# A change to a kernel

A Trainium2 kernel in Tile. Each change is traced through the code before it is run; then its result is given, and at the end why.

## The inputs

From the reference program:

~~~python
D_MODEL = 1024
BATCH = 1
SEQ = 512
DEPTH = 2
HEAD_DIM = 64
H_A = 8
KV_RANK = 128
H_IDX = 8
D_IDX = 64
TOPK_MAX = 256
H_B = 8
Q_BLOCK = 128
N_BUCKETS = 32
T5_MAX_DIST = 128
G_C = 8
CHUNK = 128
C_WIDTH = G_C * HEAD_DIM
G_D = 8
D_WIDTH = G_D * HEAD_DIM
CONV_W = 3
D_FF = 2816
N_EVEN = (DEPTH + 1) // 2
N_ODD = DEPTH // 2
ALPHA = (2.0 * DEPTH) ** 0.25
BETA = (8.0 * DEPTH) ** -0.25
LN_EPS = 1e-5
EVEN_WIDTHS = (H_A * HEAD_DIM, KV_RANK, H_IDX * D_IDX, D_IDX, H_IDX,
               H_B * HEAD_DIM, H_B * HEAD_DIM, H_B * HEAD_DIM, H_B)
ODD_WIDTHS = (C_WIDTH, C_WIDTH, D_WIDTH, D_WIDTH, D_WIDTH)
EVEN_PROJ = sum(EVEN_WIDTHS)
ODD_PROJ = sum(ODD_WIDTHS)
EVEN_MIX = H_A * HEAD_DIM + H_B * HEAD_DIM
ODD_MIX = C_WIDTH + D_WIDTH
kernel_name = "hybrid_dsa_fox_gmlp_shortconv_trunk"
_drawn_inputs = setup_inputs
def setup_inputs(seed: int = 0) -> dict:
    key = jax.random.key(seed)
    ks = jax.random.split(key, 18)
    def nrm(k, shape, scale):
        return jax.random.normal(k, shape, jnp.float32) * scale
    return {
        "x": nrm(ks[0], (BATCH, SEQ, D_MODEL), 1.0),
        "ln_g": 1.0 + nrm(ks[1], (DEPTH, 2, D_MODEL), 0.02),
        "ln_b": nrm(ks[2], (DEPTH, 2, D_MODEL), 0.02),
        "rel_bias": nrm(ks[3], (N_BUCKETS, H_A), 0.5),
        "ev_w_in": nrm(ks[4], (N_EVEN, D_MODEL, EVEN_PROJ), D_MODEL ** -0.5),
        "ev_w_uk": nrm(ks[5], (N_EVEN, H_A, KV_RANK, HEAD_DIM), KV_RANK ** -0.5),
        "ev_w_uv": nrm(ks[6], (N_EVEN, H_A, KV_RANK, HEAD_DIM), KV_RANK ** -0.5),
        "ev_b_f": jax.random.uniform(ks[7], (N_EVEN, H_B), jnp.float32, 1.0, 4.0),
        "ev_w_o": nrm(ks[8], (N_EVEN, EVEN_MIX, D_MODEL), BETA * EVEN_MIX ** -0.5),
        "od_w_in": nrm(ks[9], (N_ODD, D_MODEL, ODD_PROJ), D_MODEL ** -0.5),
        "od_sgu_g": 1.0 + nrm(ks[10], (N_ODD, G_C, HEAD_DIM), 0.02),
        "od_sgu_w": nrm(ks[11], (N_ODD, G_C, CHUNK, CHUNK), CHUNK ** -0.5),
        "od_sgu_b": 1.0 + nrm(ks[12], (N_ODD, G_C, CHUNK), 0.1),
        "od_conv_w": nrm(ks[13], (N_ODD, CONV_W, D_WIDTH), CONV_W ** -0.5),
        "od_w_o": nrm(ks[14], (N_ODD, ODD_MIX, D_MODEL), BETA * ODD_MIX ** -0.5),
        "ffn_w_up": nrm(ks[15], (DEPTH, D_MODEL, 2 * D_FF), D_MODEL ** -0.5),
        "ffn_conv_w": nrm(ks[16], (DEPTH, CONV_W, 2 * D_FF), CONV_W ** -0.5),
        "ffn_w_down": nrm(ks[17], (DEPTH, D_FF, D_MODEL), BETA * D_FF ** -0.5),
    }
def setup_inputs(seed=0):
    import zlib
    import numpy as np
    out = dict(_drawn_inputs(seed))
    spreads = {}
    factors = {'rel_bias': 3.304, 'od_sgu_g': 8.0, 'od_sgu_b': 3.646}
    for name, (base, spread) in spreads.items():
        noise = np.random.default_rng([zlib.crc32(name.encode()), seed]).standard_normal(out[name].shape)
        drawn = base * np.exp(spread * noise) if base else spread * noise
        out[name] = __import__('jax').numpy.asarray(drawn.astype(out[name].dtype))
    for name, factor in factors.items():
        out[name] = (out[name] * factor).astype(out[name].dtype)
    return out
~~~

## The kernel

This version passes the check below.

~~~python
import math
from contextlib import ExitStack
import numpy as np
import concourse.bass as bass
import concourse.tile as tile
from concourse import mybir
F32 = mybir.dt.float32
FR = mybir.dt.float32r
AF = mybir.ActivationFunctionType
ALU = mybir.AluOpType
PSUM = bass.MemoryType.PSUM
AFTER = mybir.DependencyInfo(mybir.DependencyClass.NoSync, mybir.DependencyReason.DATA)
S = 512
D = 1024
NCH = 4
HD = 64
NH = 8
TOPK = 128
FF = 2816
NFF = FF // 128
ALPHA = float(4.0 ** 0.25)
EPS = 1e-5
BIG = 1e30
TAIL = 4
SEQ = "L4BT2SDV3"
POOL_CUT = tuple(range(12, 23)) + (97, 98, 99)
S1, S2, S3, S4 = 4, 3, 1, 2
WARM, WARM2 = 7, 5
def _f(ap):
    return ap.bitcast(F32)
dve = [None]
class Stream:
    def __init__(self, nc, src, raw, parts, ahead):
        self.nc, self.src, self.raw, self.parts = nc, src, raw, parts
        self.n = src.shape[0]
        self.ahead = ahead
        self.got = {}
        self.pending = {}
        self.loaded = 0
        self.split_to = 0
        self.hooks = {}
        self.big = {}
        self.on_pool = ()
    def load_to(self, n):
        while self.loaded < min(n, self.n):
            t = self.raw.tile([128, 1024], F32, name="raw")
            self.nc.sync.dma_start(t, self.src[self.loaded])
            self.pending[self.loaded] = t
            self.loaded += 1
    def _split(self, i):
        nc = self.nc
        self.load_to(i + 1)
        t = self.pending.pop(i)
        if i in self.hooks:
            self.hooks.pop(i)(t)
        if i in self.big:
            q = self.big.pop(i)()
            hi, lo = (q[:, 2 * j:2 * j + 2].rearrange("p a b -> p (a b)") for j in range(2))
        else:
            hi = self.parts.tile([128, 1024], FR, name="whi")
            lo = self.parts.tile([128, 1024], FR, name="wlo")
        nc.scalar.copy(hi, t)
        if i in self.on_pool:
            nc.gpsimd.tensor_tensor(out=lo, in0=t, in1=_f(hi), op=ALU.subtract)
        else:
            dve[0] = nc.vector.tensor_tensor(out=lo, in0=t, in1=_f(hi), op=ALU.subtract)
        self.got[i] = (hi, lo)
    def ready(self, n):
        while self.split_to < min(n, self.n):
            self._split(self.split_to)
            self.split_to += 1
    def get(self, i):
        while self.split_to < min(i + 1 + self.ahead, self.n):
            self._split(self.split_to)
            self.split_to += 1
        return self.got.pop(i)
def _body(ctx, tc, A):
    nc = tc.nc
    E = ctx.enter_context
    cst = E(tc.tile_pool(name="cst", bufs=1))
    quads = E(tc.tile_pool(name="quads", bufs=13))
    rawp = E(tc.tile_pool(name="rawp", bufs=3))
    wp = E(tc.tile_pool(name="wp", bufs=3))
    tmp = E(tc.tile_pool(name="tmp", bufs=8))
    sm = E(tc.tile_pool(name="sm", bufs=4))
    dr = E(tc.tile_pool(name="dr", bufs=1, space=bass.MemoryType.DRAM))
    ps5 = E(tc.tile_pool(name="ps5", bufs=5, space=PSUM))
    ps3 = ExitStack()
    tri = ps3.enter_context(tc.tile_pool(name="tri", bufs=1, space=PSUM))
    more = []
    turnus = [0]
    def bank():
        turnus[0] += 1
        pool = more[0] if more and turnus[0] % 8 >= 5 else ps5
        return pool.tile([128, 512], F32, name="bank")
    def temp():
        return tmp.tile([128, 512], F32, name="temp")
    def quad(dt=FR):
        return quads.tile([128, 4, 512], dt, name="quad")
    ws = Stream(nc, A["ws"], rawp, wp, 2)
    ws.on_pool = POOL_CUT
    base = [0]
    def unit():
        i = base[0]
        base[0] += 1
        return ws.get(i)
    FIRST = 2
    misc = quad()
    xq = [[quad(), quad()], [quad(), quad()]]
    nc.vector.memset(_f(misc[:, 0]), 0.0)
    w0 = [(rawp.tile([128, 1024], F32, name="raw"), wp.tile([128, 1024], FR, name="whi"),
           wp.tile([128, 1024], FR, name="wlo")) for _ in range(FIRST)]
    def load_w(u, hf):
        c = slice(hf * 512, hf * 512 + 512)
        raw, hi, lo = (t[:, c] for t in w0[u])
        nc.sync.dma_start(raw, A["ws"][u][:, c])
        nc.scalar.copy(hi, raw)
        nc.vector.tensor_tensor(out=lo, in0=raw, in1=_f(hi), op=ALU.subtract)
    def load_x(k):
        r = temp()
        nc.sync.dma_start(r, A["xT"][:, k])
        hi, lo = xq[0][k // 4][:, k % 4], xq[1][k // 4][:, k % 4]
        nc.scalar.copy(hi, r)
        nc.vector.tensor_tensor(out=lo, in0=r, in1=_f(hi), op=ALU.subtract)
    load_w(0, 0)
    load_x(0)
    load_w(1, 0)
    for k in (1, 2, 3):
        load_x(k)
    load_w(0, 1)
    load_x(4)
    load_w(1, 1)
    for k in (5, 6, 7):
        load_x(k)
    ws.loaded = ws.split_to = base[0] = FIRST
    ident = cst.tile([128, 128], F32)
    nc.gpsimd.memset(ident, 1.0)
    nc.gpsimd.affine_select(out=ident, in_=ident, pattern=[[-1, 128]], compare_op=ALU.is_equal,
                            fill=0.0, base=0, channel_multiplier=1)
    mhalf = cst.tile([128, 1], F32)
    nc.vector.memset(mhalf, -0.5)
    mhalf8 = cst.tile([128, 8], F32)
    nc.vector.memset(mhalf8, -0.5)
    bf = cst.tile([128, 1], F32)
    nc.gpsimd.dma_start(bf[64:72], A["b_f"])
    def mm3(out, a, b, first, last):
        nc.tensor.matmul(out, a[0], b[0], start=first, stop=False)
        nc.tensor.matmul(out, a[0], b[1], start=False, stop=False)
        return nc.tensor.matmul(out, a[1], b[0], start=False, stop=last)
    def mms(out, a, b, first, last):
        for i, (u, v) in enumerate(((a[0], b[0]), (a[0], b[1]), (a[1], b[0]))):
            nc.tensor.matmul(out, u, v, start=first and i == 0, stop=last and i == 2)
            yield
    def both(*runs):
        runs = list(runs)
        while runs:
            for r in list(runs):
                if next(r, "end") == "end":
                    runs.remove(r)
    def xk(xt, k, a=0, b=S):
        return xt[0][k // 4][:, k % 4, a:b], xt[1][k // 4][:, k % 4, a:b]
    def wk(w, a, b):
        return w[0][:, a:b], w[1][:, a:b]
    def half(w, xt, p, a, b):
        for k in range(8):
            m = mm3(p[:, a:b], wk(w, k * 128, k * 128 + 128), xk(xt, k, a, b), k == 0, k == 7)
        return m
    def proj(w, xt):
        p = bank()
        half(w, xt, p, 0, S)
        return p
    def proj_steps(w, xt, p):
        for k in range(8):
            yield from mms(p, wk(w, k * 128, k * 128 + 128), xk(xt, k), k == 0, k == 7)
    last_mm = [None]
    def proj_t(us, xt, n):
        p = bank()
        for k in range(8):
            o = (k % 2) * 512
            last_mm[0] = mm3(p, xk(xt, k, n * 128, n * 128 + 128), wk(us[k // 2], o, o + 512), k == 0, k == 7)
        return p
    def cut2(hi, lo, p, scale=1.0):
        if scale == 1.0:
            nc.scalar.copy(hi, p)
            dve[0] = nc.vector.tensor_tensor(out=lo, in0=p, in1=_f(hi), op=ALU.subtract)
        else:
            nc.scalar.mul(hi, p, scale)
            dve[0] = nc.vector.scalar_tensor_tensor(out=lo, in0=p, scalar=scale, in1=_f(hi),
                                           op0=ALU.mult, op1=ALU.subtract)
    def load_gb(l, i):
        q = quad(F32)
        for s, src in enumerate((A["ln_g"], A["ln_b"])):
            nc.gpsimd.dma_start(q[:, 2 * s:2 * s + 2].rearrange("p a b -> p (a b)"),
                                src[l, i].partition_broadcast(128))
        return [q[:, j] for j in range(4)]
    def load_res(src, n):
        r = []
        for hf in range(2):
            t = temp()
            nc.gpsimd.dma_start(t, src[n * 128:n * 128 + 128, hf * 512:hf * 512 + 512])
            r.append(t)
        return r
    def ln_chunk(n, ph, res, gb, dst):
        st = sm.tile([128, 2, 6], F32, name="st")
        mv = sm.tile([128, 2], F32, name="mv")
        ve = sm.tile([128, 1], F32, name="ve")
        rs = sm.tile([128, 1], F32, name="rs")
        for hf in range(2):
            nc.vector.scalar_tensor_tensor(out=res[hf], in0=res[hf], scalar=ALPHA, in1=ph[hf],
                                           op0=ALU.mult, op1=ALU.add)
            nc.vector.bn_stats(st[:, hf], res[hf])
        nc.vector.bn_aggr(mv, st)
        nc.vector.tensor_scalar(ve, mv[:, 1:2], EPS, None, op0=ALU.add)
        nc.gpsimd.tensor_tensor(out=rs, in0=ve, in1=mhalf, op=ALU.pow)
        for hf in range(2):
            r = res[hf]
            nc.vector.scalar_tensor_tensor(out=r, in0=r, scalar=mv[:, 0:1], in1=gb[hf],
                                           op0=ALU.subtract, op1=ALU.mult)
            if n < NCH - 1:
                nc.scalar.mul(r, r, rs)
                nc.gpsimd.tensor_tensor(out=r, in0=r, in1=gb[2 + hf], op=ALU.add)
            else:
                nc.vector.scalar_tensor_tensor(out=r, in0=r, scalar=rs, in1=gb[2 + hf],
                                               op0=ALU.mult, op1=ALU.add)
            nc.sync.dma_start(dst[n * 128:n * 128 + 128, hf * 512:hf * 512 + 512], r)
    def ln_turn(n, res, xt, after):
        for hf in range(2):
            r = res[hf]
            p = bank()
            for j in range(4):
                t = nc.tensor.transpose(p[:, j * 128:j * 128 + 128], r[:, j * 128:j * 128 + 128], ident)
                if j == 0 and after is not None:
                    tc.add_manual_dep(t.ins, after.ins.name, AFTER, reason="behind the products that hide the norm")
            c = slice(n * 128, n * 128 + 128)
            cut2(xt[0][hf][:, :, c], xt[1][hf][:, :, c], p.rearrange("p (a b) -> p a b", a=4))
    def out_ln(lhs, nk, res_src, l, i, dst, nbig, last=False, begun=None):
        head = nk - TAIL
        if begun is None:
            pb = [[None, None] for _ in range(NCH)]
            for hf in range(2):
                for n in range(NCH):
                    pb[n][hf] = bank()
            for k in range(head, nk + (0 if last else nbig)):
                ws.big[base[0] + k] = quad
            for k in range(head):
                w = unit()
                for hf in range(2):
                    for n in range(NCH):
                        mm3(pb[n][hf], lhs(k, n), wk(w, hf * 512, hf * 512 + 512), k == 0, False)
        else:
            pb, run = begun
        us = [unit() for _ in range(TAIL)]
        gb = load_gb(l, i)
        xt = None if last else [[quad(), quad()], [quad(), quad()]]
        rs = []
        for n in range(NCH):
            rs.append(load_res(res_src, n))
            while begun is not None and pb[min(n + 1, NCH - 1)][1] is None and next(run, "end") != "end":
                pass
            for hf in range(2):
                for k in range(head, nk):
                    m = mm3(pb[n][hf], lhs(k, n), wk(us[k - head], hf * 512, hf * 512 + 512),
                            k == 0, k == nk - 1)
                if not last and hf == 0 and n >= 2:
                    ln_turn(n - 2, rs[n - 2], xt, m)
            ln_chunk(n, pb[n], rs[n], gb, dst)
            if not last:
                ws.ready(base[0] + n + 1)
        late = None if last else [lambda m, n=n: ln_turn(n, rs[n], xt, m) for n in (2, 3)]
        return xt, late
    def ffn(l, xt, late, res_src, dst, last):
        cw = fcw[l]
        with tc.tile_pool(name=f"ffx{l}", bufs=2) as fx:
            hq = []
            def conv(p, j):
                t = temp()
                nc.scalar.mul(t, p, cw[:, j, 2:3])
                nc.vector.scalar_tensor_tensor(out=t[:, 1:], in0=p[:, :S - 1], scalar=cw[:, j, 1:2], in1=t[:, 1:],
                                               op0=ALU.mult, op1=ALU.add)
                nc.vector.scalar_tensor_tensor(out=t[:, 2:], in0=p[:, :S - 2], scalar=cw[:, j, 0:1], in1=t[:, 2:],
                                               op0=ALU.mult, op1=ALU.add)
                return t
            for i in range(NFF):
                if i % 2 == 0:
                    hq.append(quad() if len(hq) < 9 else fx.tile([128, 4, 512], FR, name="quadx"))
                q = hq[-1]
                if i < 2:
                    if i == 0:
                        first = []
                        for j in range(4):
                            w = unit()
                            p = bank()
                            m = half(w, xt, p, 0, 256)
                            first.append((w, p))
                            if j % 2 == 1:
                                late[j // 2](m)
                        for w, p in first:
                            half(w, xt, p, 256, 512)
                    pg, pv = first[2 * i][1], first[2 * i + 1][1]
                else:
                    pg = proj(unit(), xt)
                    pv = proj(unit(), xt)
                tg = conv(pg, i)
                nc.scalar.activation(tg, tg, AF.Silu)
                tv = conv(pv, NFF + i)
                nc.vector.tensor_tensor(out=tv, in0=tg, in1=tv, op=ALU.mult)
                hi, lo = q[:, i % 2], q[:, 2 + i % 2]
                nc.scalar.copy(hi, tv)
                nc.vector.tensor_tensor(out=lo, in0=tv, in1=_f(hi), op=ALU.subtract)
            def lhs(k, n):
                c = slice(n * 128, n * 128 + 128)
                return hq[k // 2][:, k % 2, c], hq[k // 2][:, 2 + k % 2, c]
            return out_ln(lhs, NFF, res_src, l, 1, dst, 4, last)
    x1 = dr.tile([S, D], F32, name="x1")
    x2 = dr.tile([S, D], F32, name="x2")
    x3 = dr.tile([S, D], F32, name="x3")
    with ExitStack() as m0:
        M = m0.enter_context
        mc = M(tc.tile_pool(name="mc", bufs=1))
        dp = M(tc.tile_pool(name="dp", bufs=3))
        ptp = M(tc.tile_pool(name="ptp", bufs=2))
        OFF = [0, 128, 384, 768]
        oh = temp()
        nc.gpsimd.dma_start(oh[:32], A["onehot"])
        rb = mc.tile([32, NH], F32)
        nc.gpsimd.dma_start(rb, A["rel_bias"])
        q = bank()
        for _ in range(WARM):
            nc.tensor.matmul(q, misc[:, 0, :128], misc[:, 0], start=True, stop=True)
        p0 = [bank() for _ in range(FIRST)]
        for k in range(8):
            for u in range(FIRST):
                a = 128 if u else 0
                w = w0[u][1:]
                mm3(p0[u][:, a:], wk(w, k * 128, k * 128 + 128), xk(xq, k, a), k == 0, k == 7)
                if k == 0 and u == 0:
                    for _ in range(WARM2):
                        nc.tensor.matmul(q, misc[:, 0, :128], misc[:, 0], start=True, stop=True)
            if k == 6:
                p = bank()
                nc.tensor.matmul(p[:NH, :384], rb, oh[:32, :384], start=True, stop=True)
                t = temp()
                nc.vector.tensor_scalar(t[:NH, :384], p[:NH, :384], -1.0, None, op0=ALU.mult)
                tb_d = dr.tile([NH, 384], F32, name="tb_d")
                nc.gpsimd.dma_start(tb_d, t[:NH, :384])
                p = bank()
                nc.tensor.matmul(p[:, :NH], oh[:32, 384:512], rb, start=True, stop=True)
                far = mc.tile([128, NH], F32)
                nc.vector.tensor_scalar(far, p[:, :NH], -1.0, None, op0=ALU.mult)
        p = p0[0]
        cw = temp()
        nc.scalar.copy(cw, p)
        nc.scalar.copy(misc[0:64, 0], p[0:64])
        nc.vector.tensor_tensor(out=misc[0:64, 1], in0=p[0:64], in1=_f(misc[0:64, 0]), op=ALU.subtract)
        nc.scalar.copy(misc[64:128, 0], _f(misc[0:64, 0]))
        nc.vector.tensor_copy(misc[64:128, 1], _f(misc[0:64, 1]))
        z = temp()
        e = temp()
        one = temp()
        g = slice(64, 72)
        nc.scalar.activation(z[g], cw[g], AF.Identity, bias=bf[g])
        nc.vector.scalar_tensor_tensor(out=e[g], in0=z[g], scalar=-1.0, in1=z[g], op0=ALU.mult, op1=ALU.max)
        nc.scalar.activation(e[g], e[g], AF.Exp, scale=-1.0)
        nc.scalar.activation(e[g], e[g], AF.Ln, bias=1.0)
        nc.vector.scalar_tensor_tensor(out=z[g], in0=z[g], scalar=0.0, in1=e[g], op0=ALU.min, op1=ALU.subtract)
        nc.gpsimd.memset(one[g], 1.0)
        nc.vector.tensor_tensor_scan(out=cw[g], data0=one[g], data1=z[g], initial=0.0, op0=ALU.mult, op1=ALU.add)
        fk_d = dr.tile([NH, S], F32, name="fk_d")
        nc.gpsimd.dma_start(fk_d, cw[g])
        for k in range(8, 12):
            ws.big[k] = quad
        qi = [quad(), quad()]
        lt = slice(128, S)
        for m in range(4):
            if m < FIRST - 1:
                p = p0[1 + m]
            else:
                p = bank()
                half(unit(), xq, p, 128, S)
            for s, (a, b) in enumerate(((slice(0, 64), slice(64, 128)), (slice(64, 128), slice(0, 64)))):
                nc.scalar.mul(qi[s][a, m, lt], p[a, lt], float(HD ** -0.5))
                nc.vector.scalar_tensor_tensor(out=qi[s][b, m, lt], in0=p[a, lt], scalar=float(HD ** -0.5),
                                               in1=_f(qi[s][a, m, lt]), op0=ALU.mult, op1=ALU.subtract)
        p = proj(unit(), xq)
        cut2(misc[:, 2], misc[:, 3], p)
        c_hi, c_lo = misc[:, 2], misc[:, 3]
        p = bank()
        for n in range(NCH):
            nc.tensor.transpose(p[:, n * 128:n * 128 + 128], cw[:, n * 128:n * 128 + 128], ident)
        p3 = p.rearrange("p (a b) -> p a b", a=4)
        nfq = mc.tile([128, NCH, NH], F32)
        nc.scalar.mul(nfq, p3[:, :, 64:72], -1.0)
        wi = mc.tile([128, NCH, NH], F32)
        nc.scalar.mul(wi, p3[:, :, 96:104], float(NH ** -0.5))
        sel = [None] + [mc.tile([128, 128 * (j + 1)], F32, name=f"sel{j}") for j in (1, 2, 3)]
        def scores(j):
            n = 128 * (j + 1)
            for h in range(NH):
                c = slice(j * 128, j * 128 + 128)
                p = bank()
                for s in range(2):
                    nc.tensor.matmul(p[:, :n], qi[h % 2][:, h // 2, c], misc[:, s, :n], start=s == 0, stop=s == 1)
                t = temp()
                nc.scalar.activation(t[:, :n], p[:, :n], AF.Relu)
                s = wi[:, j, h:h + 1]
                if h == 0:
                    nc.vector.tensor_scalar(sel[j], t[:, :n], s, None, op0=ALU.mult)
                else:
                    nc.vector.scalar_tensor_tensor(out=sel[j], in0=t[:, :n], scalar=s, in1=sel[j],
                                                   op0=ALU.mult, op1=ALU.add)
            nc.gpsimd.affine_select(out=sel[j][:, n - 128:], in_=sel[j][:, n - 128:], pattern=[[-1, 128]],
                                    compare_op=ALU.is_ge, fill=-3e38, base=0, channel_multiplier=1)
        def choose():
            for j in (1, 2, 3):
                n = 128 * (j + 1)
                wk2 = temp()
                src = sel[j]
                for r in range(TOPK // 8):
                    m8 = sm.tile([128, 8], F32, name="m8")
                    m = nc.vector.max(out=m8, in_=src)
                    tc.add_manual_dep(m.ins, dve[0].ins.name, AFTER, reason="rounds keep pace with the products")
                    nc.vector.match_replace(out=wk2[:, :n], in_to_replace=m8, in_values=src, imm_value=-3.4e38)
                    src = wk2[:, :n]
                    yield
                nc.vector.tensor_tensor(out=sel[j], in0=wk2[:, :n], in1=sel[j], op=ALU.is_equal)
                nc.gpsimd.tensor_scalar(sel[j], sel[j], BIG, 0.0, op0=ALU.mult, op1=ALU.add)
        made = {}
        finished = set()
        bg = iter(())
        def step(n=1):
            for _ in range(n):
                next(bg, None)
        def pair_b(i):
            q = made[i] = quad()
            if i >= 1:
                ws.big[base[0] + 3] = quad
            for s, scale in ((0, -float(HD ** -0.5)), (2, 1.0)):
                w = unit()
                p = bank()
                for _ in proj_steps(w, xq, p):
                    yield
                cut2(q[:, s], q[:, s + 1], p, scale)
                if i < 2:
                    step(S2)
                yield
            finished.add(i)
        pair0 = pair_b(0)
        for _ in range(25):
            next(pair0)
        for j in (1, 2, 3):
            scores(j)
        tp_d = dr.tile([NH, 128, 384], F32, name="tp_d")
        nc.gpsimd.dma_start(tp_d, tb_d[:, None, :].to_broadcast([NH, 128, 384]))
        T5 = mc.tile([128, NH, 256], F32)
        nc.gpsimd.dma_start(T5, bass.AP(tensor=tp_d.tensor, offset=tp_d.offset + 127,
                                      ap=[[383, 128], [128 * 384, NH], [1, 256]]))
        nc.gpsimd.affine_select(out=T5[:, :, 128:], in_=T5[:, :, 128:], pattern=[[0, NH], [-1, 128]],
                                compare_op=ALU.is_ge, fill=BIG, base=0, channel_multiplier=1)
        bg = choose()
        for _ in pair0:
            pass
        us = [unit() for _ in range(4)]
        vB = [quad(), quad()]
        for n in range(NCH):
            p = proj_t(us, xq, n)
            cut2(vB[0][:, n], vB[1][:, n], p)
            step(S1)
        ukv = []
        vA = []
        def pair_a(i):
            if i == 0:
                step(100)
            if i == 0:
                ukv.append(unit())
                vA.extend([quad(), quad()])
                for n in range(NCH):
                    p = bank()
                    c = slice(n * 128, n * 128 + 128)
                    mm3(p, (c_hi[:, c], c_lo[:, c]), wk(ukv[0], 512, 1024), True, True)
                    cut2(vA[0][:, n], vA[1][:, n], p)
                    yield
            q = made[4 + i] = quad()
            p = bank()
            mm3(p, wk(ukv[0], i * 128, i * 128 + 128), (c_hi, c_lo), True, True)
            cut2(q[:, 2], q[:, 3], p)
            yield
            w = unit()
            p = bank()
            yield from proj_steps(w, xq, p)
            cut2(q[:, 0], q[:, 1], p, -float(HD ** -0.5))
            finished.add(4 + i)
        fks = []
        def load_fk(h):
            if h < NH:
                fks.append(temp())
                nc.sync.dma_start(fks[-1], fk_d[h].partition_broadcast(128))
        load_fk(0)
        load_fk(1)
        def bias_b(h):
            d = dp.tile([128, 1280], F32, name="d")
            fk = fks.pop(0)
            for j in range(NCH):
                n = 128 * (j + 1)
                o = OFF[j]
                nc.gpsimd.tensor_scalar(d[:, o:o + n], fk[:, :n], 1.0, nfq[:, j, h:h + 1],
                                        op0=ALU.mult, op1=ALU.add)
                nc.gpsimd.affine_select(out=d[:, o + n - 128:o + n], in_=d[:, o + n - 128:o + n],
                                        pattern=[[-1, 128]], compare_op=ALU.is_ge, fill=BIG, base=0,
                                        channel_multiplier=1)
            load_fk(h + 2)
            return d
        def bias_a(h):
            d = dp.tile([128, 1280], F32, name="d")
            nc.gpsimd.tensor_copy(d[:, :128], T5[:, h, 128:])
            for j in (1, 2, 3):
                n = 128 * (j + 1)
                o = OFF[j]
                nc.gpsimd.tensor_tensor(out=d[:, o + n - 256:o + n], in0=sel[j][:, n - 256:], in1=T5[:, h],
                                        op=ALU.add)
                if j > 1:
                    nc.gpsimd.tensor_scalar(d[:, o:o + n - 256], sel[j][:, :n - 256], 1.0, far[:, h:h + 1],
                                            op0=ALU.mult, op1=ALU.add)
            return d
        oq = []
        def dslice(d, j):
            return d[:, OFF[j]:OFF[j] + 128 * (j + 1)]
        st_ = {}
        biases = {}
        def bias(h):
            if h < 16:
                biases[h] = (bias_b if h < 8 else bias_a)(h % 8)
        def logits(h):
            q = made[h // 2]
            d = biases.pop(h)
            r = slice(64 * (h % 2), 64 * (h % 2) + 64)
            b01, b2, b3 = bank(), bank(), bank()
            lg = [b01[:, :128], b01[:, 128:384], b2[:, :384], b3]
            def run(j):
                n = 128 * (j + 1)
                c = slice(j * 128, j * 128 + 128)
                return mms(lg[j], (q[r, 0, c], q[r, 1, c]), (q[r, 2, :n], q[r, 3, :n]), True, True)
            both(run(0), run(2))
            both(run(1), run(3))
            st_[h] = (d, lg)
        rd_d = dr.tile([8, 2 * NCH, 128], F32, name="rd_d")
        rds = {}
        def soft(h):
            d, lg = st_[h]
            mn = sm.tile([128, 4], F32, name="mn")
            den = sm.tile([128, 4], F32, name="den")
            for j in range(NCH):
                dj = dslice(d, j)
                dve[0] = nc.vector.tensor_tensor_reduce(out=dj, in0=lg[j], in1=dj, scale=1.0, scalar=3e38,
                                               op0=ALU.add, op1=ALU.min, accum_out=mn[:, j:j + 1])
                nc.scalar.activation(dj, dj, AF.Exp, bias=mn[:, j:j + 1], scale=-1.0, accum_out=den[:, j:j + 1])
            st_[h] = (d, den)
        def soft2(h):
            d, den = st_[h]
            if h % 2 == 0:
                rds[h // 2] = sm.tile([128, 8], F32, name="rd")
            o = 4 * (h % 2)
            nc.vector.reciprocal(rds[h // 2][:, o:o + 4], den)
        PO = [0, 512, 896, 1152]
        def turn(h):
            d = st_[h][0]
            p = tri.tile([128, 1536], F32, name="tri")
            for i in range(NCH):
                for j in range(i, NCH):
                    o = PO[i] + (j - i) * 128
                    nc.tensor.transpose(p[:, o:o + 128], d[:, OFF[j] + i * 128:OFF[j] + i * 128 + 128], ident)
                    fill(1)
            if h % 2 == 1:
                nc.tensor.transpose(p[:8, 1280:1408], rds.pop(h // 2), ident)
                row = temp()[:8, :128]
                nc.scalar.copy(row, p[:8, 1280:1408])
                nc.scalar.dma_start(rd_d[h // 2], row)
            pt = ptp.tile([128, 2, 1280], FR, name="pt")
            cut2(pt[:, 0], pt[:, 1], p[:, :1280])
            st_[h] = pt
        oq = []
        ot = {}
        def values(h):
            pt = st_.pop(h)
            if h % 4 == 0:
                oq.append(quad())
            i = h // 2
            v = vB if h < 8 else vA
            b0 = 64 * (h % 2)
            r = slice(b0, b0 + 64)
            p = bank()
            m = b0 + 64
            hv = h % 8
            if h % 2 == 0:
                ot[i] = [temp()]
            t = ot[i][0]
            def run(k):
                f = slice(64 * hv - b0, 64 * hv + 64)
                c = slice(PO[k], PO[k] + 512 - 128 * k)
                return mms(p[:m, k * 128:], (v[0][:, k, f], v[1][:, k, f]), (pt[:, 0, c], pt[:, 1, c]),
                           k == 0, k == 2)
            both(run(0), run(3))
            both(run(1))
            both(run(2))
            nc.scalar.copy(t[r], p[r])
            if h % 2 == 1:
                rb = temp()
                for e in range(2):
                    nc.sync.dma_start(rb[64 * e:64 * e + 64], rd_d[i, 4 * e:4 * e + 4].rearrange(
                        "a b -> (a b)").partition_broadcast(64))
                ot[i].append(rb)
        def divide(i):
            t, rb = ot.pop(i)
            q = oq[i // 2]
            o = (q[:, i % 2], q[:, 2 + i % 2])
            eng = nc.gpsimd if i < 4 else nc.vector
            eng.tensor_tensor(out=t, in0=t, in1=rb, op=ALU.mult)
            nc.scalar.copy(o[0], t)
            eng.tensor_tensor(out=o[1], in0=t, in1=_f(o[0]), op=ALU.subtract)
        def work():
            for i in range(2, 4):
                yield from pair_b(i)
            for i in range(4):
                yield from pair_a(i)
        def lhs(k, n):
            c = slice(n * 128, n * 128 + 128)
            return oq[k // 2][:, k % 2, c], oq[k // 2][:, 2 + k % 2, c]
        pb = [[None, None] for _ in range(NCH)]
        def begin():
            us = [unit() for _ in range(4)]
            for n in range(NCH):
                for hf in range(2):
                    p = bank()
                    for k in range(4):
                        yield from mms(p, lhs(k, n), wk(us[k], hf * 512, hf * 512 + 512), k == 0, False)
                    pb[n][hf] = p
        begun = begin()
        for k in range(26, 33):
            ws.big[k] = quad
        for _ in pair_b(1):
            pass
        todo = work()
        def fill(n):
            for _ in range(n):
                next(todo, None)
        bias(0)
        for h in range(20):
            for c in SEQ:
                if c == "L" and h < 16:
                    while h // 2 not in finished and next(todo, "end") != "end":
                        pass
                    logits(h)
                    if h == 15:
                        for _ in todo:
                            pass
                        todo = begun
                elif c == "B":
                    bias(h + 1)
                elif c == "D" and h >= 4 and h % 2 == 0:
                    divide(h // 2 - 2)
                elif c == "S" and h < 16:
                    soft(h)
                    step(S3)
                    soft2(h)
                    step(S4)
                elif c == "T" and 1 <= h <= 16:
                    turn(h - 1)
                elif c == "V" and 2 <= h <= 17:
                    values(h - 2)
                elif c.isdigit():
                    fill(int(c))
        ps3.close()
        more.append(ps3.enter_context(tc.tile_pool(name="ps3", bufs=3, space=PSUM)))
        fcw = [None, None]
        for l in range(2):
            fcw[l] = cst.tile([128, 2 * NFF, 3], F32, name=f"fcw{l}")
            nc.gpsimd.dma_start(fcw[l], A["fcw"][l])
        xt, late = out_ln(lhs, 8, A["x"], 0, 0, x1, 2, begun=(pb, begun))
    xt, late = ffn(0, xt, late, x1, x2, False)
    with ExitStack() as m1:
        M = m1.enter_context
        mc = M(tc.tile_pool(name="mc1", bufs=1))
        vp = M(tc.tile_pool(name="vp", bufs=2))
        sg = mc.tile([128, 512], F32)
        nc.gpsimd.dma_start(sg, A["sgu_g"].partition_broadcast(128))
        sb = mc.tile([128, NH], F32)
        nc.gpsimd.dma_start(sb, A["sgu_b"])
        ocw = mc.tile([128, 4, 3], F32)
        nc.gpsimd.dma_start(ocw, A["ocw"])
        def mask_w(t):
            nc.gpsimd.affine_select(out=t, in_=t, pattern=[[0, 8], [1, 128]], compare_op=ALU.is_ge,
                                    fill=0.0, base=0, channel_multiplier=-1)
        ws.hooks[base[0] + 8] = mask_w
        us = [unit() for _ in range(4)]
        vq = [quad(), quad()]
        for n in range(NCH):
            p = proj_t(us, xt, n)
            if n < 2:
                late[n](last_mm[0])
            t = vp.tile([128, 8, HD], F32, name="vt")
            nc.scalar.activation(t.rearrange("p a b -> p (a b)"), p, AF.Gelu_apprx_tanh)
            st = sm.tile([128, 8, 6], F32, name="st8")
            mv = sm.tile([128, 8, 2], F32, name="mv8")
            ve = sm.tile([128, 8], F32, name="ve8")
            for gi in range(8):
                nc.vector.bn_stats(st[:, gi], t[:, gi])
                nc.vector.bn_aggr(mv[:, gi], st[:, gi])
            nc.vector.tensor_scalar(ve, mv[:, :, 1], EPS, None, op0=ALU.add)
            nc.gpsimd.tensor_tensor(out=ve, in0=ve, in1=mhalf8, op=ALU.pow)
            for gi in range(8):
                nc.vector.tensor_scalar(t[:, gi], t[:, gi], mv[:, gi, 0:1], ve[:, gi:gi + 1],
                                        op0=ALU.subtract, op1=ALU.mult)
            t = t.rearrange("p a b -> p (a b)")
            nc.vector.tensor_tensor(out=t, in0=t, in1=sg, op=ALU.mult)
            nc.scalar.copy(vq[0][:, n], t)
            nc.vector.tensor_tensor(out=vq[1][:, n], in0=t, in1=_f(vq[0][:, n]), op=ALU.subtract)
        us = [unit() for _ in range(4)]
        uq = quad(F32)
        for n in range(NCH):
            p = proj_t(us, xt, n)
            nc.scalar.activation(uq[:, n], p, AF.Gelu_apprx_tanh)
        w = unit()
        for gp in range(4):
            p = bank()
            for j in range(2):
                gi = 2 * gp + j
                f = slice(gi * HD, gi * HD + HD)
                mm3(p[:, j * 256:j * 256 + 256], wk(w, gi * 128, gi * 128 + 128),
                    (vq[0][:, :, f], vq[1][:, :, f]), True, True)
            for j in range(2):
                gi = 2 * gp + j
                f = slice(gi * HD, gi * HD + HD)
                nc.vector.scalar_tensor_tensor(
                    out=uq[:, :, f], in0=p[:, j * 256:j * 256 + 256].rearrange("p (a b) -> p a b", a=4),
                    scalar=sb[:, gi:gi + 1], in1=uq[:, :, f], op0=ALU.add, op1=ALU.mult)
        oq = [quad() for _ in range(4)]
        for i in range(4):
            pz = proj(unit(), xt)
            y = temp()
            nc.scalar.copy(y, pz)
            ft = i
            p = bank()
            for n in range(NCH):
                nc.tensor.transpose(p[:, n * 128:n * 128 + 128], uq[:, n, ft * 128:ft * 128 + 128], ident)
            cut2(oq[ft // 2][:, ft % 2], oq[ft // 2][:, 2 + ft % 2], p)
            pc = proj(unit(), xt)
            nc.vector.tensor_tensor(out=y, in0=pc, in1=y, op=ALU.mult)
            t = temp()
            nc.scalar.mul(t, y, ocw[:, i, 2:3])
            for dlt in (1, 2):
                nc.vector.scalar_tensor_tensor(out=t[:, dlt:], in0=y[:, :S - dlt], scalar=ocw[:, i, 2 - dlt:3 - dlt],
                                               in1=t[:, dlt:], op0=ALU.mult, op1=ALU.add)
            pb = proj(unit(), xt)
            nc.vector.tensor_tensor(out=t, in0=pb, in1=t, op=ALU.mult)
            q = oq[2 + i // 2]
            hi, lo = q[:, i % 2], q[:, 2 + i % 2]
            nc.scalar.copy(hi, t)
            nc.vector.tensor_tensor(out=lo, in0=t, in1=_f(hi), op=ALU.subtract)
        def lhs(k, n):
            c = slice(n * 128, n * 128 + 128)
            return oq[k // 2][:, k % 2, c], oq[k // 2][:, 2 + k % 2, c]
        xt, late = out_ln(lhs, 8, x2, 1, 0, x3, 2)
    ffn(1, xt, late, x3, A["out"], True)
    ps3.close()
def _fm(w):
    m = w.shape[1] // 128
    return w.reshape(8, 128, m, 128).transpose(2, 1, 0, 3).reshape(m, 128, 1024)
def _tm(w):
    return w.reshape(4, 2, 128, 512).transpose(0, 2, 1, 3).reshape(4, 128, 1024)
def _layout(I):
    f = {}
    ev, od = I["ev_w_in"][0], I["od_w_in"][0]
    o = np.cumsum([0, 512, 128, 512, 64, 8, 512, 512, 512, 8])
    q_a, c_kv, q_i, k_i, w_i, q_b, k_b, v_b, f_i = [ev[:, o[i]:o[i + 1]] for i in range(9)]
    zero = np.zeros((1024, 24), np.float32)
    u, v, g_b, g_c, z = [od[:, 512 * i:512 * i + 512] for i in range(5)]
    q_b, k_b, q_a, z, g_c, g_b = [_fm(t) for t in (q_b, k_b, q_a, z, g_c, g_b)]
    w_uk = I["ev_w_uk"][0].transpose(1, 0, 2).reshape(128, 512)
    w_uv = I["ev_w_uv"][0].transpose(1, 0, 2).reshape(128, 512)
    sgu = I["od_sgu_w"][0].transpose(2, 0, 1).reshape(1, 128, 1024)
    parts = [_fm(np.concatenate([k_i, f_i, zero, w_i, zero], 1)), _fm(q_i), _fm(c_kv), q_b[:1], k_b[:1], _tm(v_b)]
    for i in range(1, 4):
        parts += [q_b[i:i + 1], k_b[i:i + 1]]
    parts += [np.concatenate([w_uk, w_uv], 1)[None], q_a]
    wo = I["ev_w_o"][0].reshape(8, 128, 1024)
    parts += [wo[4:], wo[:4]]
    def ffn(l):
        up = _fm(I["ffn_w_up"][l])
        n = NFF
        inter = np.stack([up[:n], up[n:]], 1).reshape(2 * n, 128, 1024)
        return [inter, I["ffn_w_down"][l].reshape(n, 128, 1024)]
    parts += ffn(0)
    parts += [_tm(v), _tm(u), sgu]
    for i in range(4):
        parts += [z[i:i + 1], g_c[i:i + 1], g_b[i:i + 1]]
    parts += [I["od_w_o"][0].reshape(8, 128, 1024)]
    parts += ffn(1)
    f["ws"] = np.concatenate(parts, 0)
    x = I["x"][0]
    f["x"] = x
    f["xT"] = x.T.reshape(8, 128, S).transpose(1, 0, 2)
    f["ln_g"], f["ln_b"] = I["ln_g"], I["ln_b"]
    f["rel_bias"] = I["rel_bias"]
    f["b_f"] = I["ev_b_f"][0].reshape(NH, 1)
    f["fcw"] = I["ffn_conv_w"].reshape(2, 3, 2 * NFF, 128).transpose(0, 3, 2, 1)
    f["ocw"] = I["od_conv_w"][0].reshape(3, 4, 128).transpose(2, 1, 0)
    f["sgu_g"] = I["od_sgu_g"][0].reshape(512)
    f["sgu_b"] = I["od_sgu_b"][0].T
    oh = np.zeros((32, 512), np.float32)
    for i in range(384):
        n = max(255 - i, 0)
        b = n if n < 16 else min(31, 16 + int(np.log(np.float32(n) / np.float32(16)) / np.float32(math.log(8.0))
                                              * np.float32(16)))
        oh[b, i] = 1.0
    oh[31, 384:] = 1.0
    f["onehot"] = oh
    return {k: np.ascontiguousarray(v, dtype=np.float32) for k, v in f.items()}
def kernel(**inputs):
    import concourse.bacc as _bacc
    from concourse.bass_utils import run_bass_kernel_spmd as _run
    host = _layout({k: np.asarray(v) for k, v in inputs.items()})
    nc = _bacc.Bacc("TRN2", target_bir_lowering=False, num_devices=1)
    arrays, A = {}, {}
    for k, a in host.items():
        arrays[f"in_{k}_dram"] = a
        A[k] = nc.dram_tensor(f"in_{k}_dram", a.shape, mybir.dt.from_np(a.dtype), kind="ExternalInput").ap()
    A["out"] = nc.dram_tensor("out_0_dram", (S, D), F32, kind="ExternalOutput").ap()
    with tile.TileContext(nc, schedule_with_timeline_sim=True) as tc:
        with ExitStack() as ctx:
            _body(ctx, tc, A)
    r = _run(nc, [arrays], core_ids=[0])
    return np.asarray(r.results[0]["out_0_dram"]).reshape(1, S, D)
~~~

## The check

Each version is built for the chip and then run in the instruction-level simulator with its race detector on. The run must end, and the outputs must be finite and agree with the reference within bounds. A version can fail by a data race, a semaphore race, a deadlock, NaN or inf, wrong values, a read of memory that it has not written, or a refusal by the build. The simulator fills memory that was never written with NaN and refuses most reads of bytes that still belong to an earlier tile. Tile gives a tile its slot at its first write; tiles of one tag take their slots in the order in which the code first writes them, while other ready work may be reordered; a deadlock over slots is found when the kernel is built.

## Change 1, to the kernel above

~~~diff
--- before.py
+++ after.py
@@ -22,7 +22,8 @@
 EPS = 1e-5
 BIG = 1e30
 TAIL = 4
-SEQ = "L4BT2SDV3"
+SEQ = "L0 4 S0 T0 B0 L1 4 S1 V1 3 L2 2 S2 T1 B1 R0 R1 4 V0 D 3"
+GROUPS = ((3,), (2, 0), (1,))
 POOL_CUT = tuple(range(12, 23)) + (97, 98, 99)
 S1, S2, S3, S4 = 4, 3, 1, 2
 WARM, WARM2 = 7, 5
@@ -317,7 +318,8 @@
     with ExitStack() as m0:
         M = m0.enter_context
         mc = M(tc.tile_pool(name="mc", bufs=1))
-        dp = M(tc.tile_pool(name="dp", bufs=3))
+        dp = M(tc.tile_pool(name="dp", bufs=4))
+        t5p = M(tc.tile_pool(name="t5p", bufs=2))
         ptp = M(tc.tile_pool(name="ptp", bufs=2))
         OFF = [0, 128, 384, 768]
         oh = temp()
@@ -451,11 +453,13 @@
             scores(j)
         tp_d = dr.tile([NH, 128, 384], F32, name="tp_d")
         nc.gpsimd.dma_start(tp_d, tb_d[:, None, :].to_broadcast([NH, 128, 384]))
-        T5 = mc.tile([128, NH, 256], F32)
-        nc.gpsimd.dma_start(T5, bass.AP(tensor=tp_d.tensor, offset=tp_d.offset + 127,
-                                      ap=[[383, 128], [128 * 384, NH], [1, 256]]))
-        nc.gpsimd.affine_select(out=T5[:, :, 128:], in_=T5[:, :, 128:], pattern=[[0, NH], [-1, 128]],
-                                compare_op=ALU.is_ge, fill=BIG, base=0, channel_multiplier=1)
+        def load_t5(h):
+            t = t5p.tile([128, 256], F32, name="t5")
+            nc.sync.dma_start(t, bass.AP(tensor=tp_d.tensor, offset=tp_d.offset + 127 + 128 * 384 * h,
+                                         ap=[[383, 128], [1, 256]]))
+            nc.gpsimd.affine_select(out=t[:, 128:], in_=t[:, 128:], pattern=[[-1, 128]],
+                                    compare_op=ALU.is_ge, fill=BIG, base=0, channel_multiplier=1)
+            return t
         bg = choose()
         for _ in pair0:
             pass
@@ -511,11 +515,12 @@
             return d
         def bias_a(h):
             d = dp.tile([128, 1280], F32, name="d")
-            nc.gpsimd.tensor_copy(d[:, :128], T5[:, h, 128:])
+            t5 = load_t5(h)
+            nc.gpsimd.tensor_copy(d[:, :128], t5[:, 128:])
             for j in (1, 2, 3):
                 n = 128 * (j + 1)
                 o = OFF[j]
-                nc.gpsimd.tensor_tensor(out=d[:, o + n - 256:o + n], in0=sel[j][:, n - 256:], in1=T5[:, h],
+                nc.gpsimd.tensor_tensor(out=d[:, o + n - 256:o + n], in0=sel[j][:, n - 256:], in1=t5,
                                         op=ALU.add)
                 if j > 1:
                     nc.gpsimd.tensor_scalar(d[:, o:o + n - 256], sel[j][:, :n - 256], 1.0, far[:, h:h + 1],
@@ -529,33 +534,37 @@
         def bias(h):
             if h < 16:
                 biases[h] = (bias_b if h < 8 else bias_a)(h % 8)
-        def logits(h):
-            q = made[h // 2]
-            d = biases.pop(h)
-            r = slice(64 * (h % 2), 64 * (h % 2) + 64)
-            b01, b2, b3 = bank(), bank(), bank()
-            lg = [b01[:, :128], b01[:, 128:384], b2[:, :384], b3]
-            def run(j):
+        def logits(i, js):
+            q = made[i]
+            for x in range(2):
+                p = bank()
+                o = 0
+                for j in js:
+                    n = 128 * (j + 1)
+                    lgs[2 * i + x, j] = p[:, o:o + n]
+                    o += n
+            def run(j, x):
                 n = 128 * (j + 1)
                 c = slice(j * 128, j * 128 + 128)
-                return mms(lg[j], (q[r, 0, c], q[r, 1, c]), (q[r, 2, :n], q[r, 3, :n]), True, True)
-            both(run(0), run(2))
-            both(run(1), run(3))
-            st_[h] = (d, lg)
+                r = slice(64 * x, 64 * x + 64)
+                return mms(lgs[2 * i + x, j], (q[r, 0, c], q[r, 1, c]), (q[r, 2, :n], q[r, 3, :n]), True, True)
+            for j in js:
+                both(run(j, 0), run(j, 1))
+        lgs = {}
         rd_d = dr.tile([8, 2 * NCH, 128], F32, name="rd_d")
         rds = {}
-        def soft(h):
-            d, lg = st_[h]
-            mn = sm.tile([128, 4], F32, name="mn")
-            den = sm.tile([128, 4], F32, name="den")
-            for j in range(NCH):
-                dj = dslice(d, j)
-                dve[0] = nc.vector.tensor_tensor_reduce(out=dj, in0=lg[j], in1=dj, scale=1.0, scalar=3e38,
-                                               op0=ALU.add, op1=ALU.min, accum_out=mn[:, j:j + 1])
-                nc.scalar.activation(dj, dj, AF.Exp, bias=mn[:, j:j + 1], scale=-1.0, accum_out=den[:, j:j + 1])
-            st_[h] = (d, den)
+        def soft(i, js):
+            for h in (2 * i, 2 * i + 1):
+                if h not in st_:
+                    st_[h] = (biases.pop(h), sm.tile([128, 4], F32, name="den"), sm.tile([128, 4], F32, name="mn"))
+                d, den, mn = st_[h]
+                for j in js:
+                    dj = dslice(d, j)
+                    dve[0] = nc.vector.tensor_tensor_reduce(out=dj, in0=lgs.pop((h, j)), in1=dj, scale=1.0, scalar=3e38,
+                                                   op0=ALU.add, op1=ALU.min, accum_out=mn[:, j:j + 1])
+                    nc.scalar.activation(dj, dj, AF.Exp, bias=mn[:, j:j + 1], scale=-1.0, accum_out=den[:, j:j + 1])
         def soft2(h):
-            d, den = st_[h]
+            den = st_[h][1]
             if h % 2 == 0:
                 rds[h // 2] = sm.tile([128, 8], F32, name="rd")
             o = 4 * (h % 2)
@@ -629,6 +638,8 @@
             us = [unit() for _ in range(4)]
             for n in range(NCH):
                 for hf in range(2):
+                    while 2 * n + hf >= 3 and not more:
+                        yield
                     p = bank()
                     for k in range(4):
                         yield from mms(p, lhs(k, n), wk(us[k], hf * 512, hf * 512 + 512), k == 0, False)
@@ -643,31 +654,36 @@
             for _ in range(n):
                 next(todo, None)
         bias(0)
-        for h in range(20):
-            for c in SEQ:
-                if c == "L" and h < 16:
-                    while h // 2 not in finished and next(todo, "end") != "end":
+        bias(1)
+        for i in range(10):
+            for c in SEQ.split():
+                x = int(c[-1]) if c[0] in "TVR" else 0
+                if c.isdigit():
+                    fill(int(c))
+                elif c[0] == "L" and i < 8:
+                    while i not in finished and next(todo, "end") != "end":
                         pass
-                    logits(h)
-                    if h == 15:
+                    logits(i, GROUPS[int(c[1])])
+                    if i == 7 and c == "L2":
                         for _ in todo:
                             pass
                         todo = begun
-                elif c == "B":
-                    bias(h + 1)
-                elif c == "D" and h >= 4 and h % 2 == 0:
-                    divide(h // 2 - 2)
-                elif c == "S" and h < 16:
-                    soft(h)
-                    step(S3)
-                    soft2(h)
-                    step(S4)
-                elif c == "T" and 1 <= h <= 16:
-                    turn(h - 1)
-                elif c == "V" and 2 <= h <= 17:
-                    values(h - 2)
-                elif c.isdigit():
-                    fill(int(c))
+                elif c[0] == "S" and i < 8:
+                    soft(i, GROUPS[int(c[1])])
+                    step(1)
+                elif c[0] == "R" and i < 8:
+                    soft2(2 * i + x)
+                    step(1)
+                elif c[0] == "B" and i < 8:
+                    bias(2 * i + 2 + int(c[1]))
+                elif c[0] == "T" and 1 <= i <= 8:
+                    turn(2 * i - 2 + x)
+                elif c == "V1" and 2 <= i <= 9:
+                    values(2 * i - 3)
+                elif c == "V0" and 1 <= i <= 8:
+                    values(2 * i - 2)
+                elif c == "D" and i >= 2:
+                    divide(i - 2)
         ps3.close()
         more.append(ps3.enter_context(tc.tile_pool(name="ps3", bufs=3, space=PSUM)))
         fcw = [None, None]
~~~

### Trace

1. The hunks, in order.
- `SEQ` becomes space-separated tokens, one string per head pair. `GROUPS = ((3,), (2, 0), (1,))` is new.
- `dp` goes from 3 to 4 bufs. Pool `t5p` (2 bufs) is added.
- Resident `T5` is replaced by `load_t5(h)`, a `[128, 256]` tile per head, loaded on the sync queue. `bias_a` reads `t5`.
- `logits(i, js)` and `soft(i, js)` work on a pair and a block group. `lgs` holds the PSUM slices. `st_` becomes `(d, den, mn)`.
- `begin` yields before its fourth bank until `more` is filled.
- The driver runs 10 pair trips and calls `bias(1)` beforehand.

2. Space. `dp` grows by 1280*4 = 5120 B. `t5p` adds 2*1024 = 2048 B. `T5` frees 8*256*4 = 8192 B. The net is −1024 B per partition. PSUM stays at `ps5` 5 + `tri` 3 = 8 banks.

3. Are the logits slices legal? Group (3,) fills 512 columns. Group (2, 0) uses 0:384 and 384:512. Group (1,) uses 256. Each fits one 2 KiB bank. In group (2, 0), j=0 starts with `start=True`, which clears the bits of the whole bank, as the Trainium skill's PSUM page states. The loop `for j in js: both(run(j, 0), run(j, 1))` has finished j=2 by then, and clearing leaves its data, so nothing is lost.

4. Do two row tiles meet in one bank? `r = slice(64 * x, 64 * x + 64)` puts x=0 and x=1 on different row tiles, and the PSUM page warns about those sharing a bank. `p = bank()` sits inside `for x in range(2)`, so each row tile has its own bank.

5. Bank pressure. L0 holds 2 banks until S0, L1 until S1, L2 until S2, and `work` holds at most one. V1 falls between S1 and L2. After L2 of trip 7, `begin` adds one bank beside the two of L2; by trip 8 it holds three plus one for `values`. All counts are at most 5. The new wait stops `begin` at 2*n+hf = 3. It yields, so `fill` returns, and `more.append` comes before `out_ln` drives `run`. No endless loop.

6. Banks in `out_ln`. pb00, pb01 and pb10 lie in `ps5`. Before chunk 0, pb11 is finished and pb20 begun: at most 5 in `ps5`, at most 2 in `more`. Before chunk 1, pb10 to pb30 are live, again at most 5 in `ps5`. From n=2 on, pb20 to the last `ln_turn` bank are eight consecutive calls, of which `turnus[0] % 8 >= 5` sends exactly three to `more`. Every phase fits.

7. Lifetimes of `d` (4 slots). `bias(0)` and `bias(1)` precede the loop; trip 0 makes 2 and 3. Trip 1 runs T0 (`turn(0)`, last reader of d0) before B0 (`bias(4)`), and T1 before B1. A middle trip repeats this. At trip 7, `bias(16)` is stopped by `if h < 16`.

8. Order of `pt`, with 2 slots. Trip i runs `turn(2i-2)`, `values(2i-3)`, `turn(2i-1)`, `values(2i-2)`. Each turn reuses the slot of the head two back, whose `values` has already been issued. Trip 9 ends with `values(15)`. Even heads precede odd, so `ot[i] = [temp()]` exists before the append.

9. Denominators. R0 and R1 of trip i write `rds[i]`; `turn(2i+1)` pops it in trip i+1 and stores `rd_d`; `values(2i+1)` reads it in trip i+2; D there runs `divide(i)` after V1. Trip 9 gives `divide(7)`. `begin` reads outputs 0–3, made by trip 5, well before trip 7.

10. Is `sel` finished before `bias_a`? The explicit steps before B0 of trip 3 are 3 + 16 + 6 + 15 + 1 = 41, fewer than the 49 that `choose` needs. That alone would read unfinished scores. But L0 of trip 3 waits for `3 in finished`. The `next` that adds 3 runs straight on into `pair_a(0)`, whose `step(100)` ends `choose`. `bias(8)` is traced later, so this closes.

11. Quads (13 slots). Trip 0 advances `work` by 20, later trips by 40 (two turns of ten transposes), plus one forced at trip 3.
- Trip 3, next 105: xq 4, misc 1, vB 2, made3, weight 19, oq0, vA 2, made4 = 13.
- Trip 4, next 155: xq 4, misc, vB 2, oq0, vA 2, made4–6 = 13.
- Trip 4, next 180, after D wrote oq1: xq 4, vB 2, oq0, oq1, vA 2, made5–7 = 13, because the last read of misc, the `mm3` with `(c_hi, c_lo)`, precedes the write of made7.

The count is tight but never exceeds 13. After next 204 xq is free, and the weights 26–28 come in trip 7.

12. The T5 view. Element (p, c) of head h sits at 128*384*h + 127 + 383p + c, which is row p, column 127 − p + c. Columns run from 0 to 382, inside 384, and match the old view. `[[-1, 128]]` with channel multiplier 1 keeps p ≥ c as before. `load_t5` writes all 256 columns before the copy and the adds. The load moved to the sync queue. The DMA page says that only completion semaphores order dependent DMAs; Tile generates them from the access to `tp_d.tensor`, and the old read went through an equally hand-built access pattern.

13. Small tiles. `mn` and `den` have 4 bufs, with two heads per trip and last readers in S2 and R. `den` and `mn` are written block by block for all four j before `soft2`. Temps peak near seven: two `fk`, one `wk2`, two `t`, one `rb`, one `row`. The operands keep engine and memory: VectorE reads one PSUM tensor, GpSimd only SBUF.

14. Weighing. No fault was followed to a failure. The riskiest new access is the read of `sel` in `bias(8)`, closed by `step(100)` behind L0 of trip 3. Next comes the quad pool at exactly 13, closed by the release of misc. Some doubt remains over the scheduler and the raw `tp_d` view. The forecast is a pass.

Verdict before the run: it passes the check (chance of passing: 84 in 100).

### Result

The version passed the check. It also gave the right result on a Trainium2 chip.

## Why change 1 passed

A near version deadlocked:

~~~text
DeadlockException: Deadlock detected!
Tile bank_2576 (needed by I-2578, InstMatmult from kernel.py::153) is waiting for a slot of tag 'bank' (without tag= or offset=, a tile's tag is its name) of pool 'ps5' (bufs=5); all of that tag's slots are held by bank_2422, bank_2460, bank_2495, bank_2519, bank_2557.
Tile quad_2667 (needed by I-2668, InstDMACopy from kernel.py::194) is waiting for a slot of tag 'quad' (without tag= or offset=, a tile's tag is its name) of pool 'quads' (bufs=13); all of that tag's slots are held by quad_1292, quad_1560, quad_1561, quad_1774, quad_2161, quad_2409, quad_2414, quad_2419, quad_2465, quad_2649, quad_2654, quad_2659, quad_2664.
[cut]
~~~

From that version to this one:

~~~diff
--- before.py
+++ after.py
@@ -549,5 +549,6 @@
                 r = slice(64 * x, 64 * x + 64)
                 return mms(lgs[2 * i + x, j], (q[r, 0, c], q[r, 1, c]), (q[r, 2, :n], q[r, 3, :n]), True, True)
-            both(*[run(j, x) for j in js for x in range(2)])
+            for j in js:
+                both(run(j, 0), run(j, 1))
         lgs = {}
         rd_d = dr.tile([8, 2 * NCH, 128], F32, name="rd_d")
@@ -638,4 +639,6 @@
             for n in range(NCH):
                 for hf in range(2):
+                    while 2 * n + hf >= 3 and not more:
+                        yield
                     p = bank()
                     for k in range(4):
~~~

The easiest place to break is the bank budget while `begin()` runs ahead of the last `values` calls.

Without the guard, after `L2` of trip 7 the fills advance `begin` by 2+10+4+3 = 19, and each bank takes 12 products. In trip 8 the fifth bank opens at advance 49, inside `T1` (advances 43 to 52). `ps5` is then full. `V0` next calls `values(14)`, which needs a sixth.

`begin`'s banks are released only after `out_ln` adds the products of outputs 4 to 7, and output 7 needs heads 14 and 15. That is a circle. The message shows it: `bank_2576`, needed by a matmul, waits while five banks hold `ps5`. That the waiter is `values(14)` is likely; `quad_2667`, a DMA tile, is likely `load_gb` stuck behind it.

`while 2 * n + hf >= 3 and not more: yield` caps `begin` at three banks, leaving two for `values`. `fill` returns at each yield, and `more.append` precedes the drain in `out_ln`.

In the old kernel the order of calls protected it: `values(15)` came at advance 44, with four banks held.

The deciding rule comes from the message and the code: a tag's slots are finite, and a tile frees its slot only after its last access.

The trace in hindsight. The forecast was right. Step 5 decided it: it named the wait at `2*n+hf = 3`, counted three `begin` banks plus one for `values`, and saw that the yield prevents an endless loop. Step 6 carried the count into `out_ln`. The recounts agree: −1024 B in step 2, 41 steps in step 10, 13 quads at advances 105, 155 and 180 in step 11, columns 0 to 382 in step 12. The pass settles the doubts left in step 14, the scheduler and the raw `tp_d` view; the chip run gave the right result too.

To carry over. When a schedule change lets a background generator open accumulators early, count the banks it holds at each later foreground bank call, and check whether releasing them depends on that call's result.
